# A change to a kernel

A Trainium2 kernel in raw Bass. Each change is traced through the code before it is run; then its result is given, and at the end why.

## The inputs

From the reference program:

~~~python
D_MODEL = 1024
BATCH = 1
SEQ = 256
DEPTH = 2
GRID_W = 64
CTX_LEN = 256
EPS = 1e-6
F32 = jnp.float32
MLA_HEADS = 4
MLA_Q_RANK = 256
MLA_KV_RANK = 128
MLA_NOPE = 64
MLA_ROPE = 32
MLA_V = 64
MLA_QK = MLA_NOPE + MLA_ROPE
Q_BLOCK = 128
ROPE_BASE = 10000.0
HG_HEADS = 4
HG_DK = 64
HG_DV = 64
ML_HEADS = 4
ML_DK = 64
ML_DV = 64
RT_HEADS = 4
RT_DK = 64
RT_DV = 64
CHUNK = 64
N_BRANCH = 4
BRANCH_W = 256
D_FF = 4 * D_MODEL
IN_SIZES = (
    MLA_Q_RANK, MLA_KV_RANK, MLA_ROPE,
    HG_HEADS * HG_DK, HG_HEADS * HG_DV, HG_HEADS * HG_DK, HG_HEADS * HG_DK, HG_HEADS * HG_DV,
    ML_HEADS * ML_DK, ML_HEADS * ML_DK, ML_HEADS * ML_DV, ML_HEADS * ML_DV, 4 * ML_HEADS,
    RT_HEADS * RT_DK, RT_HEADS * RT_DK, RT_HEADS * RT_DV, RT_HEADS * RT_DV,
    N_BRANCH * D_MODEL,
)
IN_WIDTH = sum(IN_SIZES)
kernel_name = 'hybrid_mla_hgrn2_mlstm_retention_dit'
~~~

The reference program's inputs, by name, type and shape:

~~~text
x: float32 [1, 256, 1024]
c: float32 [1, 1024]
ctx: float32 [1, 256, 1024]
c_ctx: float32 [1024]
w_mod: float32 [2, 1024, 6144]
b_mod: float32 [2, 6144]
norm1_g: float32 [2, 1024]
norm2_g: float32 [2, 1024]
w_in: float32 [2, 1024, 7856]
mla_qa_g: float32 [2, 256]
mla_kva_g: float32 [2, 128]
w_uq: float32 [2, 256, 384]
w_ukv: float32 [2, 128, 512]
mla_qn_g: float32 [2, 96]
mla_kn_g: float32 [2, 96]
hg_lb_raw: float32 [2, 256]
hg_norm_g: float32 [2, 64]
ml_gate_b: float32 [2, 16]
ml_norm_g: float32 [2, 64]
rt_decay_logit: float32 [2, 2, 4]
rt_norm_g: float32 [2, 64]
w_branch: float32 [2, 4, 256, 1024]
w_out: float32 [2, 1024, 1024]
w_ff1: float32 [2, 1024, 4096]
w_ff2: float32 [2, 4096, 1024]
~~~

## The kernel

This version passes the check below. Parts that the changes do not touch are left out, as marked.

~~~python
from contextlib import ExitStack
import concourse.bass as bass
from concourse import mybir
ALU = mybir.AluOpType
ACT = mybir.ActivationFunctionType
F32 = mybir.dt.float32
F32R = mybir.dt.float32r
BF16 = mybir.dt.bfloat16
U16 = mybir.dt.uint16
AX_X = mybir.AxisListType.X
P = 128
D = 1024
# ... lines 13 to 25 left out
MERGES = [(l, n, m) for l in range(DEPTH) for n in (2 - 1, 2, 3, 0) for m in range(KD)]
SLOTS = 3
SLOT = KD * 256 + 2 * 256
IN_COLS = {
    "ql": (0, 256), "kv": (256, 384), "kr": (384, 416),
    "hq": (416, 672), "hv": (672, 928), "hff": (928, 1184), "hfb": (1184, 1440), "hg": (1440, 1696),
    "mq": (1696, 1952), "mk": (1952, 2208), "mv": (2208, 2464), "mo": (2464, 2720), "mg": (2720, 2736),
# ... lines 33 to 36 left out
FILL = {
    0: [("hg", 0), ("hg", 1)],
    1: [("mq", 0)], 2: [("mq", 1)], 4: [("mk", 0)], 8: [("mk", 1)],
    16: [("mv", 0), ("mv", 1)], 32: [("mv", 2), ("mv", 3)], 64: [("mo", 0)],
    128: [("mo", 1)],
# ... lines 42 to 49 left out
    def at(self, event):
        return self.sem, self.reached.get(event, 1)
# ... lines 52 to 80 left out
PARTED = [("in", n) for n in ("hff", "hfb", "hv", "hg", "mq", "mk", "mv", "mo", "rq", "rk", "rv", "rg")]
# ... lines 82 to 87 left out
def in_parts(l, n):
    return n != ML or l == 0
def part_key(l, part):
    return (part[0], l) + part[1:]
def part_product(l, part):
    kind, j = part[0], part[-1]
    if kind == "in":
        return j, l, 3 if j in VALUES else 1
    return ("wo", l, 2 * j + 1) if kind == "out" else ("gt", l, part[1], 2 * j + 1)
# ... lines 97 to 106 left out
def ff_product(l, f, j=1):
    kind, _, b, *half = ff_block(l, f)
    return ("f1", l, 2 * b + j) if kind == "ff1" else ("f2", l, b, half[0])
def gate_blocks(l, n, js=range(4)):
    return [key for j in js for key in [("gate", l, n, j)] + extra(l, "gate", (n, j))]
def weight_plan():
    plan = []
    for l in range(DEPTH):
        for n in ("hff", "hfb", "hq", "hv", "hg", "mq", "mk", "mv", "mo", "rq", "rk", "rv", "rg"):
# ... lines 116 to 143 left out
def build(nc, io, reached):
    with ExitStack() as ctx:
# ... lines 146 to 157 left out
        SG = sb("SG", 3 * T)[:, :].rearrange("p (a t) -> p a t", a=3)
# ... lines 159 to 174 left out
        with ExitStack() as shared:
            H, OUT, ACC, arena, X, ring, crow = [shared.enter_context(nc.sbuf_tensor(name, [P, units * T + PADDED.get(name, 0)], F32))
                                  for name, units in (("H", KD), ("OUT", 4), ("ACC", KD), ("arena", 45), ("X", KD),
                                                      ("ring", SLOTS * SLOT // T), ("crow", 4))]
        parts = ctx.enter_context(nc.sbuf_tensor("parts", [P, (3 * KD + 4 + 45 + SLOTS * SLOT // T + 4) * T + sum(PADDED.values())], F32R))
# ... lines 180 to 183 left out
        X = X[:, PADDED["X"]:].rearrange("p (k t) -> p k t", k=KD)
# ... lines 185 to 238 left out
        def branch_before(n, j):
            i = PARTED.index(("gate", n, j)) - 2
            before = PARTED[i]
            return before[1:] if before[0] == "gate" else None
# ... lines 243 to 347 left out
        s_ml = signal("mixer_low")
# ... lines 349 to 359 left out
        new_last = {}
# ... lines 361 to 364 left out
        def sources(key):
            kind, l = key[0], key[1]
            if kind == "mod" and key[1:] in MIXER_DOTS + DOTS:
                n = (MIXER_DOTS + DOTS).index(key[1:])
                return [(0, 2048, io["w_mod_rows"][:, n * 2048:(n + 1) * 2048])]
            if kind == "mod":
                return [(0, 2048, io["w_mod"][:, key[2] * 2048:(key[2] + 1) * 2048])]
            if kind == "in":
                a, b = IN_COLS[key[2]]
                main = [(0, KD * (b - a), io["w_in"][l, :, KD * a:KD * b])]
                if key[2] != "mo":
# ... lines 376 to 379 left out
            if kind == "gate":
# ... lines 381 to 384 left out
            if kind == "up":
                return [(0, 768, io["w_uq"][l]), (768, 1280, io["w_ukv"][l])]
            if kind == "out":
                return [(0, 2048, io["w_out"][l, :, key[2] * 2048:(key[2] + 1) * 2048])]
            if kind == "ff1":
# ... lines 390 to 394 left out
        for n, key in enumerate(plan):
            slot_count[n % SLOTS] += 16 * len(sources(key))
            ready.append(slot_count[n % SLOTS])
        def weights(pe, key, cols=None):
            n = place[key]
            pe.wait_ge(loaded[n % SLOTS].sem, ready[n])
            return ring[:, (n % SLOTS) * SLOT:(n % SLOTS + 1) * SLOT]
        FW, BW = slice(0, 64), slice(64, P)
        def bank_of(name):
            return PS[banks.get(name, 0)]
        def read(eng, name):
            eng.wait_ge(*product.at(name))
            return bank_of(name)
        def freed(name, sig, event):
            new_frees[name] = (sig, event)
        def lgam(l, d, h):
            return sm[:, 8 * l + 4 * d + h:8 * l + 4 * d + h + 1]
        def quad(h):
            return slice(32 * h, 32 * h + 32)
        def first_key(t):
            return t // 2 * 2
        block = ctx.enter_context(nc.Block())
        @block.tensor
        def _(pe):
            turn = [0]
            holder = {}
            def bank(name, fixed=None):
                b = ROTATING + fixed if fixed is not None else turn[0] % ROTATING
                turn[0] += fixed is None
                before = holder.get(b)
                if before is not None and frees:
                    sig, event = frees[before]
                    pe.wait_ge(*signals[sig].at(event))
                holder[b] = name
                new_banks[name] = b
                return PS[b]
            def dense(name, w, cols, rhs, kt, n, m=P):
                ps = bank(name)
                for k in range(kt):
                    last = pe.matmul(ps[0:m, 0:n], w[:, k, cols:cols + m], rhs[:, k, 0:n],
                                     start=(k == 0), stop=(k == kt - 1))
                last.then_inc(*product.up(name))
            def split(l, part):
                kind, c = part[0], 256
                if kind == "in":
                    a, b = IN_COLS[part[1]]
                    c = b - a
                return [w[:, 0:KD * c].rearrange("p (k c) -> p k c", k=KD) for w in (high_of(part), low_of(l, part))]
            def parted(key, l, part, j, x_hi, x_lo, n, first=None, m=P, fixed=None):
                w_hi, w_lo = split(l, part)
                ps = bank(key, fixed)
                c = slice(j * P, j * P + m)
                for k in range(KD):
                    if j == 0 and k % 4 == 0:
                        pe.wait_ge(*s_ml.at(("w", l, part, k // 4)))
                    if first:
                        pe.wait_ge(*s_ml.at((first, l, k)))
                    hi, lo = [in_turns(x[:, k, 0:n]) for x in (x_hi, x_lo)]
                    pe.matmul(ps[0:m, 0:n], w_hi[:, k, c], hi, start=(k == 0), stop=False)
                    pe.matmul(ps[0:m, 0:n], w_hi[:, k, c], lo, start=False, stop=False)
                    last = pe.matmul(ps[0:m, 0:n], w_lo[:, k, c], hi, start=False, stop=(k == KD - 1))
                last.then_inc(*product.up(key))
            def value_step(l, name, j, k, ps):
                w_hi, w_lo = split(l, ("in", name))
                t = slice(j * P, (j + 1) * P)
                if j == 0 and k % 4 == 0:
                    pe.wait_ge(*s_ml.at(("w", l, ("in", name), k // 4)))
                hi, lo = in_turns(w_hi[:, k, :]), in_turns(w_lo[:, k, :])
                pe.matmul(ps[:, 0:256], M_HI[l][:, k, t], hi, start=(k == 0), stop=False)
                pe.matmul(ps[:, 0:256], M_HI[l][:, k, t], lo, start=False, stop=False)
                last = pe.matmul(ps[:, 0:256], M_LO[l][:, k, t], hi, start=False, stop=(k == KD - 1))
                if k == KD - 1:
                    last.then_inc(*product.up((name, l, j)))
            def proj(l, name, j):
                nt = T if l == 0 else LAT
                key = (name, l, j)
                new_last[("in", l, name)] = key
                if name in VALUES:
                    ps = bank(key)
                    for k in range(KD):
                        value_step(l, name, j, k, ps)
                else:
                    parted(key, l, ("in", name), j, M_HI[l], M_LO[l],
                           nt if name in ("hq", "hg", "mq", "mo", "rq", "rg", "ql") else T)
            def gate_products(l):
                new_last[("in", l, "mo")] = ("mgp", l)
                pe.wait_ge(*s_ml.at(("mg", l)))
                ps = bank(("mgp", l))
                for k in range(KD):
                    for x in (M_HI[l], M_LO[l]):
                        last = pe.matmul(ps[0:96, :], MG_W[:, k, :], in_turns(x[:, k, :]), start=(k == 0 and x is M_HI[l]),
                                         stop=(k == KD - 1 and x is M_LO[l]))
                last.then_inc(*product.up(("mgp", l)))
            def gate_columns(l):
                pe.wait_ge(*s_pa.at(("mgc", l)))
                ps = bank(("mg", l, 0))
                for i in range(4):
                    for r in (FW, BW):
                        last = pe.matmul(ps[r, i * 16:(i + 1) * 16], SG[64:96, 0, i * P + r.start:i * P + r.stop],
                                         tab("sel16")[64:96], start=True, stop=True)
                last.then_inc(*product.up(("mg", l, 0)))
            def rope_sum(l):
                ps = bank(("krope", l))
                for h in range(HEADS):
                    last = pe.matmul(ps[quad(h), :], tab("sel", 64), SG[0:64, 0, :], start=True, stop=True)
                last.then_inc(*product.up(("krope", l)))
            def modulate_rows(ps, w, i, first, last_one):
                for k in range(KD):
                    c = 32 * (k % 4)
                    last = pe.matmul(ps[c:c + 32, 0:256], conditions(k, i), w[:, k, :],
                                     start=(first and k < 4), stop=(last_one and k >= 4))
                return last
            def condition_rows():
                for q in range(4):
                    ps = bank(("crow", q), fixed=q - ROTATING)
                    pe.wait_ge(*s_sil.at("row"))
                    pe.matmul(ps[:, :], ones_row, crow_row[:, q * T:(q + 1) * T], start=True, stop=True)\
                        .then_inc(*product.up(("crow", q)))
            def busy(name, n):
                ps = bank(("busy",) + name, fixed=1)
                for i in range(n):
                    last = pe.matmul(ps[:, 0:256], tab("ident"), tf[:, 0:256], start=True, stop=True)
                last.then_inc(*product.up(("busy",) + name))
                new_frees[("busy",) + name] = ("product", ("busy",) + name)
            def warm(n):
                for i in range(n):
                    pe.matmul(PS[ROTATING - 1][:, 0:256], tab("ident"), tf[:, 0:256], start=True, stop=True)
            def first_rows(i):
                if i == 0:
                    pe.wait_ge(*s_sil.at("wide"))
                ps = bank(("mrow", i), fixed=-2 + i % 2)
                for x in range(2):
                    pe.wait_ge(s_first[2 * i + x].sem, 16)
                    last = modulate_rows(ps, first_block(2 * i + x), x, x == 0, x == 1)
                last.then_inc(*product.up(("mrow", i)))
            def first_columns(i):
                pe.wait_ge(*s_row.at(("row", i)))
                ps = bank(("mcol", i), fixed=1)
                for j in range(2):
                    a = 256 * (i % 2) + j * P
                    for r in (FW, BW):
                        last = pe.matmul(ps[r, 4 * j:4 * j + 4], SQ[:, 0, a + r.start:a + r.stop], tab("sel")[:, 0:4],
                                         start=True, stop=True)
                last.then_inc(*product.up(("mcol", i)))
            def first_products(l):
                tiles = [(bank((name, l, j)), name, j) for name, j in FIRST_TILES]
                if l == 0:
                    first_columns(0)
                    warm(4)
                for k in range(KD):
                    pair = k // 2 + 1 if l == 0 and k % 2 == 0 and k // 2 + 1 < FIRST else None
                    pe.wait_ge(*s_h.at(("h", l, 0, k)))
                    for ps, name, j in tiles:
                        w_hi = split(l, ("in", name))[0][:, k, j * P:(j + 1) * P]
                        if k % 4 == 0:
                            pe.wait_ge(*s_mh.at(("w", l, ("in", name), k // 4)))
                        pe.matmul(ps[:, :], w_hi, in_turns(M_HI[l][:, k, :]), start=(k == 0), stop=False)
                    for ps, name, j in tiles:
                        w_lo = split(l, ("in", name))[1][:, k, j * P:(j + 1) * P]
                        if k % 4 == 0:
                            pe.wait_ge(*s_ml.at(("w", l, ("in", name), k // 4)))
                        pe.matmul(ps[:, :], w_lo, in_turns(M_HI[l][:, k, :]), start=False, stop=False)
                    if pair:
                        first_rows(pair)
                    pe.wait_ge(*s_hl.at(("ml", l, k)))
                    for ps, name, j in tiles:
                        w_hi = split(l, ("in", name))[0][:, k, j * P:(j + 1) * P]
                        last = pe.matmul(ps[:, :], w_hi, in_turns(M_LO[l][:, k, :]), start=False, stop=(k == KD - 1))
                        if k == KD - 1:
                            last.then_inc(*product.up((name, l, j)))
                            new_last[("in", l, name)] = (name, l, j)
# ... lines 566 to 595 left out
            def merge(l, n, ms=range(KD), ahead=()):
                nt = T if l == 0 else LAT
                last_round = 1 if l == 0 else 0
                for m in ms:
# ... lines 600 to 604 left out
                    if in_parts(l, n):
# ... lines 606 to 610 left out
                    if i:
                        new_last[("gate", l, n, j)] = ("br", l, n, m)
            def branch_parted(l, n, j, i, nt):
# ... lines 614 to 618 left out
                if i == 0:
                    pe.wait_ge(*s_ml.at(("branch", l, n, j)))
                for k in range(2):
                    if i + j == 0:
                        pe.wait_ge(*s_ml.at(("out", l, n, k)))
# ... lines 624 to 735 left out
            def hgrn_values(l):
                new_last[("in", l, "rv")] = ("rv", l, 3)
# ... lines 738 to 769 left out
            def mlstm_rows(l):
                pe.wait_ge(*s_lv.at(("before", l, 1, 3)))
# ... lines 772 to 880 left out
            def mla_heads(l):
# ... lines 882 to 919 left out
                new_last[("up", l)] = ("av", l, 1)
# ... lines 921 to 976 left out
            def ff_multiply(l, f):
                nt = T if l == 0 else LAT
                kind, _, b, *half = ff_block(l, f)
                kt, width = (KD, 256) if kind == "ff1" else (16, P)
                w_hi, w_lo = [w.rearrange("p (k c) -> p k c", k=kt) for w in ff_parts(l, f)]
                x_hi, x_lo = (H_HI, H_LO) if kind == "ff1" else (HID_HI, HID_LO)
# ... lines 983 to 1010 left out
                        last = pe.matmul(ps[:, 0:nt], w_hi, in_turns(H_LO[:, k, inner(l)]), start=False, stop=(k == KD - 1))
                        if k == KD - 1:
                            last.then_inc(*product.up(ff_product(l, f, j)))
            pe.wait_ge(*s_mod.at("zero"))
            condition_rows()
            pe.wait_ge(s_tab.sem, 16)
            for l in range(DEPTH):
                nt = T if l == 0 else LAT
                rounds = range(2 if l == 0 else 1)
                norm_sum(l, 0)
                if l == 0:
                    first_rows(0)
                first_products(l)
                def fill(tiles):
                    for name, j in tiles:
                        proj(l, name, j)
                fill([("hq", 0), ("hq", 1)])
                fill([("hv", j) for j in range(4)])
                hgrn_self(l)
                fill(FILL[0])
                for L in LEVELS:
                    hgrn_level(l, L)
                    fill(FILL[L])
                hgrn_cross(l)
                fill(FILL[128])
                hgrn_far(l)
                gate_products(l)
                fill([("rq", 0), ("rq", 1)])
                gate_columns(l)
                fill([("rk", 0), ("rk", 1)])
                mlstm_rows(l)
                hgrn_values(l)
                mlstm_turn(l)
                rope_sum(l)
                for j in range(2):
                    proj(l, "rg", j)
                    if j == 0:
                        for i in range(2):
                            branch_sum(HG, l, i)
                merge(l, HG, [0, 1])
                mlstm(l)
                proj(l, "kv", 0)
                for j in range(2):
                    proj(l, "ql", j)
                for g in rounds:
                    branch_turn(ML, l, g)
                merge(l, ML, [0])
                retention_turn(l)
                mla_heads(l)
                retention(l)
                gate(l, RT, 0)
                for j in range(2):
                    branch_sum(RT, l, j)
                gate(l, RT, 1)
                mla_scores(l, 0)
                merge(l, RT, [0, 1], ahead=[(RT, 0), (RT, 1)])
                for t, (before, after) in enumerate(RT_FILL[l]):
                    merge(l, RT, before)
                    if not before:
                        gate(l, MLA, 0)
                    mla_weights(l, t)
                    merge(l, RT, after)
                    if not after:
                        gate(l, MLA, 1)
                    if t + 1 < nt // P:
                        mla_scores(l, t + 1)
                    else:
                        mla_spread(l)
                    mla_output(l, t)
                gate(l, MLA, AHEAD[l] - 1)
                merge(l, MLA, ahead=[(MLA, m) for m in range(AHEAD[l])])
                for b in range(4):
                    for j in range(2):
                        parted(("wo", l, 2 * b + j), l, ("out", b), j, A_HI[:, :, inner(l)], A_LO[:, :, inner(l)], nt,
                               "a" if b + j == 0 else None)
                    new_last[("out", l, b)] = ("wo", l, 2 * b + 1)
                norm_sum(l, 1)
                ff_first(l)
                for f in range(1, FF_STEPS):
                    if f > 1:
# ... lines 1091 to 1096 stand in the diff
                    last = blocks_last[plan[n - SLOTS]]
                    before = plan[n - SLOTS]
# ... lines 1099 to 1104 stand in the diff
                    sp.dma_start(ring[:, base + a:base + b], src).then_inc(loaded[n % SLOTS].sem, 16)
            sp.dma_start(csv, io["c"]).then_inc(s_cond.sem, 16)
            sp.dma_start(crow_row, io["c_rows"][0:1]).then_inc(s_crow_mixer.sem, 16)
            for i in range(2):
                sp.dma_start(X[:, 4 * i:4 * i + 4], io["x"][:, 4 * i:4 * i + 4]).then_inc(s_input[i].sem, 16)
            def load_first(i):
                for x in range(2):
                    a = (i + FIRST * x) * 2048
                    sp.dma_start(unit(4 * (2 * i + x), 4), io["w_mod"][:, a:a + 2048]).then_inc(s_first[2 * i + x].sem, 16)
            sp.dma_start(tf[:, :], io["tables"]).then_inc(s_tab.sem, 16)
            sp.dma_start(par[:, :], io["params"]).then_inc(s_par.sem, 16)
            load_first(0)
            for i in range(2):
                _, _, src = sources(plan[i])[0]
                sp.dma_start(ring[:, i * SLOT:i * SLOT + 1024], src[:, 0:1024]).then_inc(s_half[i].sem, 16)
            load_first(1)
            load_first(2)
            for i in range(2):
                _, _, src = sources(plan[i])[0]
                sp.dma_start(ring[:, i * SLOT + 1024:i * SLOT + 2048], src[:, 1024:2048]).then_inc(loaded[i].sem, 16)
            load_first(3)
            load(2)
            sp.dma_start(tb[:, :], io["tables16"]).then_inc(s_masks.sem, 16)
            def load_home(b):
                n = MIXER_DOTS.index((0, b)) * 2048
                sp.dma_start(home(b), io["w_mod_rows"][:, n:n + 2048]).then_inc(s_home[b].sem, 16)
            for b, pair in ((8, 1), (9, 2), (10, 2), (11, 3)):
                sp.wait_ge(*product.at(("mrow", pair)))
                load_home(b)
            for n in range(3, len(plan)):
                load(n)
                if plan[n] == ("in", 0, "mo"):
                    sp.wait_ge(*s_hl.at(("ml", 0, KD - 1)))
                    load_home(15)
                if plan[n][0] == "gate" and plan[n][2:] == (HG, 1):
                    l = plan[n][1]
                    sp.wait_ge(*product.at(("o", HG, l, 1)))
                    sp.wait_ge(*s_hd.at(("early", l, 256)))
                    sp.dma_start(RTAB, io["tables_rt"]).then_inc(s_rtab.sem, 16)
                if plan[n][:3] == ("gate", 0, MLA) and plan[n][3] < 3:
                    b = 17 + plan[n][3]
                    sp.wait_ge(*s_dot.at(("mod", 0, b - 1)))
                    load_home(b)
                if plan[n] == ff_block(0, 2):
                    sp.wait_ge(*product.at(("wo", 0, KD - 1)))
                    sp.dma_start(crow, io["c_rows"]).then_inc(s_crow.sem, 16)
                if plan[n] == ("in", 1, "hq"):
                    for i, ks in enumerate((slice(0, 6), slice(6, KD))):
                        sp.wait_ge(*s_x.at(("x", 0, 1, ks.stop - 1)))
                        sp.dma_start(io["spill"][:, ks], X[:, ks, 0:LAT]).then_inc(s_spill[i].sem, 16)
                if plan[n][0] == "gate" and plan[n][2:] == (RT, 2):
                    l = plan[n][1]
                    sp.wait_ge(*s_og.at(("og", RT, l, 1)))
                    if l:
                        for i in range(2):
                            sp.wait_ge(s_spill[i].sem, 16)
                    sp.dma_start(XR[:, :, 0:LAT] if l else XR, io["spill"] if l else io["x"]).then_inc(s_xr.sem, 16)
                    if l == 0:
                        sp.wait_ge(*product.at(("o", RT, 0, 1)))
                        sp.dma_start(unit(13, 4), io["c_rows"]).then_inc(s_crow_late.sem, 16)
                        load_home(16)
                if plan[n][0] == "up":
                    sp.wait_ge(*s_og.at(("og", HG, plan[n][1], 1)))
                    sp.dma_start(unit(27), io["tables_mla"]).then_inc(s_atab.sem, 16)
            for ks in (slice(0, 4), slice(4, 7), slice(7, KD)):
                sp.wait_ge(*s_x.at(("x", DEPTH - 1, 1, ks.stop - 1)))
                sp.dma_start(io["out"][:, ks], X[:, ks, 0:LAT]).then_inc(s_out.sem, 16)
            sp.wait_ge(s_out.sem, 3 * 16)
        @block.scalar
        def _(act):
            def square(l, w, k):
                n = T if (w == 0 or l == 0) else LAT
                if l == 0 and w == 0 and k % 4 == 0:
                    act.wait_ge(s_input[k // 4].sem, 16)
                if l > 0 or w > 0:
                    x = (l if w else l - 1, 0 if w else 1, k)
                    if k == KD - 1:
                        for s in range(n // LAT):
                            a = slice(s * LAT, (s + 1) * LAT)
                            act.wait_ge(*s_x.at(("x", *x) if (s + 1) * LAT == n else ("first", *x)))
                            act.activation(ACC[:, k, a], X[:, k, a], ACT.Square, scale=D ** -0.5)\
# ... lines 1186 to 1190 left out
            def norm(l, w):
                n = T if (w == 0 or l == 0) else LAT
                if w or l:
                    act.preload_act_table_set("natural_log_exp_and_others")
# ... lines 1195 to 1203 left out
                if l == 0 and w == 0:
                    act.preload_act_table_set("natural_log_exp_and_others")
# ... lines 1206 to 1255 left out
            def part_high(l, part):
                before = before_part(l, part) if part in PARTED else None
                if before:
                    act.wait_ge(*product.at(before))
# ... lines 1260 to 1268 left out
                if part[0] == "gate" and in_parts(l, part[1]):
# ... lines 1270 to 1272 left out
                    act.activation(branch_high(n, j), raw[:, 2048:2560].rearrange("p (k c) -> p k c", k=2), ACT.Copy)\
                        .then_inc(*s_mh.up(("branch", l, n, j)))
# ... lines 1275 to 1288 left out
            def gate_high(l):
                raw = weights(act, ("in", l, "mo"))[:, 2048:2048 + KD * 48]
                act.activation(MG_W[:, :, 64:80], raw[:, 0:KD * 16].rearrange("p (k c) -> p k c", k=KD), ACT.Copy)
                act.activation(MG_W[:, :, 0:32], raw[:, KD * 16:KD * 48].rearrange("p (k c) -> p k c", k=KD), ACT.Copy)\
                    .then_inc(*s_mh.up(("mg", l)))
            def gate_rows(l):
                ps = read(act, ("mgp", l))
                freed(("mgp", l), "projected_scalar", ("mgc", l))
# ... lines 1297 to 1327 left out
            def evac(l, name, j):
# ... lines 1329 to 1353 left out
                    ps = read(act, key)
                    last = act.activation(by_halves(LK[:, j, :]), from_turns(ps[:, :]), ACT.Copy, scale=HD ** -0.5)
                elif name == "mo":
                    ps = read(act, key)
                    last = act.activation(by_halves(LO[:, j, 0:nt]), from_turns(ps[:, 0:nt]), ACT.Sigmoid)
                elif name == "rg":
                    ps = read(act, key)
                    last = act.activation(by_halves(RG[:, j, 0:nt]), from_turns(ps[:, 0:nt]), ACT.Silu)
                else:
                    return
                freed(key, "projected_scalar", key)
                last.then_inc(*s_pa.up(key))
            def hgrn_cross(l):
                n = T if l == 0 else LAT
                for j in range(2):
                    for d in range(2):
                        ps = read(act, ("h128", l, j, d))
                        freed(("h128", l, j, d), "hgrn_cross", ("x128", l, j, d))
                        o = XP1[:, 2 * j:2 * j + 2, 0:n].rearrange("p i (g d t) -> p i g d t", d=2, t=P)[:, :, :, d, :]
                        i = ps[:, 0:n].rearrange("p (i g t) -> p i g t", i=2, t=P)
                        act.activation(o, i, ACT.Copy).then_inc(*s_hx.up(("x128", l, j, d)))
                for name, j in FILL[128]:
                    evac(l, name, j)
                part_high(l, ("in", "rq"))
                for h in range(HEADS):
                    ps = read(act, ("h256", l, h))
                    freed(("h256", l, h), "hgrn_cross", ("x256", l, h))
                    act.activation(XP2[:, h, :], ps[:, :], ACT.Copy).then_inc(*s_hx.up(("x256", l, h)))
            def branch_features(n, l):
                nt = T if l == 0 else LAT
                for j in range(2):
                    ps = read(act, ("o", n, l, j))
                    act.activation(SQ[:, j, 0:nt], ps[:, 0:nt], ACT.Square, scale=HD ** -0.5)\
                        .then_inc(*s_oa.up(("osq", n, l, j)))
                part_high(l, ("gate", HG, 0) if n == HG else next_part(("gate", RT, 0)))
                act.preload_act_table_set("natural_log_exp_and_others")
                if n == HG:
                    rope_rows(l)
                for j in range(2):
                    ps = read(act, ("os", n, l, j))
                    freed(("os", n, l, j), "branch_raw", ("oln", n, l, j))
                    act.activation(RS[:, j, 0:nt], ps[:, 0:nt], ACT.Ln, bias=tab("eps")).then_inc(*s_oa.up(("oln", n, l, j)))
                for j in range(2):
                    act.wait_ge(*s_oa.at(("oln", n, l, j)))
                    act.activation(RS[:, j, 0:nt], RS[:, j, 0:nt], ACT.Exp, scale=-0.5).then_inc(*s_oa.up(("ort", n, l, j)))
            def branch_tokens(l):
                rounds = range(2 if l == 0 else 1)
                act.wait_ge(*s_lp.at(("add", l, HEADS - 1)))
                for g in rounds:
                    src = LOT[:, 2 * g:2 * g + 2, :, :].rearrange("p s h f -> p (s h f)")
                    act.activation(SQ[:, g, :], src, ACT.Square).then_inc(*s_oa.up(("osq", ML, l, g)))
                act.preload_act_table(ACT.Sqrt)
                for g in rounds:
                    act.wait_ge(*s_ov.at(("sum", ML, l, g)))
                    act.activation(broot[:, g, :], bsum[:, g, :], ACT.Sqrt, bias=tab("eps"), scale=1.0 / HD)\
                        .then_inc(*s_oa.up(("ort", ML, l, g)))
            def gate(l, n, m):
                nt = T if l == 0 else LAT
                ps = read(act, ("gt", l, n, m))
                freed(("gt", l, n, m), "merge_gate", ("sg", l, n, m))
                i = MERGES.index((l, n, m))
                if i >= 3:
                    before = MERGES[i - 3]
                    act.wait_ge(*(s_mv.at(("mp", *before)) if before[1] == HG else s_ma.at(("acc", *before))))
                act.activation(SG[:, i % 3, 0:nt], ps[:, 0:nt], ACT.Tanh, scale=0.5).then_inc(*s_sg.up(("sg", l, n, m)))
            def merge(l, n, ms=range(KD), ahead=()):
                for m in ms:
                    if m % 2 == 0:
                        part_high(l, next_part(("gate", n, m // 2)))
                    if m not in ahead:
                        gate(l, n, m)
                    if n == MLA and m >= 2:
                        merged_high(l, [m - 2])
            def log_sigmoid_parts(a, b, src):
                act.activation(a, src, ACT.Abs).then_inc(*s_la.up(("ls", "abs", act_step[0])))
                act.wait_ge(*s_la.at(("ls", "abs", act_step[0])))
                act.activation(a, a, ACT.Exp, scale=-1.0).then_inc(*s_la.up(("ls", "exp", act_step[0])))
                act.wait_ge(*s_la.at(("ls", "exp", act_step[0])))
                last = act.activation(b, a, ACT.Ln, bias=1.0)
                act_step[0] += 1
                return last
            act_step = [0]
            def mlstm_gates(l):
                act.wait_ge(*s_pv.at(("mg", l, 0)))
                f = gates.rearrange("p s (d x h) -> p s d x h", d=2, x=2)[:, :, :, 1, :]
                act.wait_ge(*s_lv.at(("fcopy", l)))
                log_sigmoid_parts(gtmp, gtmp2, logf).then_inc(*s_la.up(("ln1p", l)))
            def swap_halves(l):
                act.wait_ge(*s_pa.at(("mk", l, 1)))
                for o, i in ((LQ2, LQ[:, :, 0:LAT]), (LK2, LK[:, :, LAT:T])):
                    for x in range(2):
                        a, b = slice(64 * x, 64 * x + 64), slice(64 - 64 * x, P - 64 * x)
                        last = act.activation(o[a], i[b], ACT.Copy)
                last.then_inc(*s_la.up(("swapped", l)))
            def mlstm(l):
                nt = T if l == 0 else LAT
                nb = 6 if l == 0 else 4
                ps = read(act, ("lm", l))
                freed(("lm", l), "mlstm_scalar", ("em", l))
                act.activation(EMT[:, 0:nt // P, :], ps[:, 0:nt // 2].rearrange("p (s g) -> p s g", g=64), ACT.Exp,
                               scale=-1.0).then_inc(*s_la.up(("em", l)))
                for h in range(HEADS):
                    for d in range(2):
                        act.wait_ge(*s_lv.at(("dist", l, h, d)))
                        act.activation(LE[d][:, 0:nb, :], LE[d][:, 0:nb, :], ACT.Exp, scale=-1.0)\
                            .then_inc(*s_la.up(("exp", l, h, d)))
                    merge(l, HG, HG_FILL[h])
            def retention_decays():
                for l in range(DEPTH):
                    act.wait_ge(*s_rv.at(("deccopy", l)))
                    log_sigmoid_parts(sm[:, 16 + 8 * l:24 + 8 * l], sm[:, 32 + 8 * l:40 + 8 * l], sm[:, 8 * l:8 * l + 8])\
                        .then_inc(*s_la.up(("rln", l)))
            def retention_decay(l, h):
                if h == 0:
                    act.wait_ge(s_rtab.sem, 16 * (l + 1))
                    act.wait_ge(*s_rv.at(("lgam", l)))
                for d, (far, e) in enumerate(((RADF, RD[h]), (RADB, RDB))):
                    if h and d:
                        act.wait_ge(*s_rp.at(("d", l, h - 1)))
                    act.activation(e, far, ACT.Exp, scale=lgam(l, d, h)).then_inc(*s_ra.up(("e", l, h, d)))
            def mla_keys(l):
                act.wait_ge(*s_og.at(("og", HG, l, 1)))
                ps = read(act, ("kv", l, 0))
                act.activation(by_halves(AKV), from_turns(ps[:, :]), ACT.Copy).then_inc(*s_aa.up(("kvc", l)))
                freed(("kv", l, 0), "mla_scalar", ("kvsq", l))
                act.activation(by_halves(SQ[:, 0, :]), from_turns(ps[:, :]), ACT.Square).then_inc(*s_aa.up(("kvsq", l)))
            def mla_latents(l):
                nt = T if l == 0 else LAT
                last_round = 1 if l == 0 else 0
                for j in range(2):
                    ps = read(act, ("ql", l, j))
                    act.activation(by_halves(AQL[:, j, 0:nt]), from_turns(ps[:, 0:nt]), ACT.Copy).then_inc(*s_aa.up(("qlc", l, j)))
                    if j:
                        act.wait_ge(*product.at(("ot", ML, l, 0)))
                    freed(("ql", l, j), "mla_scalar", ("qlsq", l, j))
                    act.activation(by_halves(QL_SQ[j][:, 0:nt]), from_turns(ps[:, 0:nt]), ACT.Square).then_inc(*s_aa.up(("qlsq", l, j)))
                retention_decay(l, 1)
                if in_parts(l, ML):
                    out_high(ML, l)
                else:
                    act.wait_ge(*s_og.at(("og", ML, l, last_round)))
                gate(l, ML, 0)
                act.preload_act_table(ACT.Sqrt)
                ps = read(act, ("kvs", l))
                freed(("kvs", l), "mla_scalar", ("kvrt", l))
                act.activation(aroot[:, 0:4], ps[:, 0:4], ACT.Sqrt, bias=tab("eps"), scale=1.0 / 128)\
                    .then_inc(*s_aa.up(("kvrt", l)))
                ps = read(act, ("qls", l))
                freed(("qls", l), "mla_scalar", ("qlrt", l))
                act.activation(aroot[:, 4:4 + nt // P], ps[:, 0:nt // P], ACT.Sqrt, bias=tab("eps"), scale=1.0 / 256)\
                    .then_inc(*s_aa.up(("qlrt", l)))
                part_high(l, next_part(("gate", ML, 0)))
                retention_decay(l, 2)
            def mla_head_norms(l):
                nt = T if l == 0 else LAT
                merge(l, ML, [1])
                for x, bs in enumerate((range(3), (2, 0, 1))):
                    n = nt if x == 0 else T
                    for b in bs:
                        if (x, b) == (1, 2):
                            act.wait_ge(*s_aa.at(("krope", l)))
                            src = KROPE
                        else:
                            act.wait_ge(*s_av.at((("aqc", "akc")[x], l, b)))
                            src = (AQ, AK)[x][:, b, 0:n]
                        act.activation(ASQ[x][b][:, 0:n], src, ACT.Square, scale=QK ** -0.5)\
                            .then_inc(*s_aa.up(("hsq", l, x, b)))
                merge(l, ML, [2])
                act.preload_act_table_set("natural_log_exp_and_others")
# ... lines 1523 to 1559 left out
            for l in range(DEPTH):
# ... lines 1561 to 1585 left out
                part_high(l, ("in", "mo"))
                gate_high(l)
                hgrn_halves(l)
                evac(l, "mo", 0)
# ... lines 1590 to 1617 left out
                for t, (before, after) in enumerate(RT_FILL[l]):
                    merge(l, RT, before)
                    if not before:
# ... lines 1621 to 1655 left out
        def _(dve):
# ... lines 1657 to 1720 left out
            def part_low(l, part, halves=range(2)):
# ... lines 1722 to 1726 left out
                for x in halves:
                    c = slice(h * x, h * (x + 1))
                    dve.wait_ge(*s_mh.at(("w", l, part, x)))
                    dve.tensor_tensor(lo[:, c], raw[:, c], hi[:, c], ALU.subtract).then_inc(*s_ml.up(("w", l, part, x)))
                if part[0] == "gate" and in_parts(l, part[1]):
                    n, j = part[1:]
                    dve.wait_ge(*s_mh.at(("branch", l, n, j)))
                    dve.tensor_tensor(branch_low(l, n, j), raw[:, 2048:2560].rearrange("p (k c) -> p k c", k=2),
                                      branch_high(n, j), ALU.subtract).then_inc(*s_ml.up(("branch", l, n, j)))
            def out_low(n, l):
                nt = T if l == 0 else LAT
                for j in range(2):
                    dve.wait_ge(*s_mh.at(("out", l, n, j)))
                    dve.tensor_tensor(OUT_LO[n][:, j, 0:nt], OUT[:, n % 2, j, 0:nt], OUT_HI[n][:, j, 0:nt], ALU.subtract)\
                        .then_inc(*s_ml.up(("out", l, n, j)))
            def gate_low(l):
                a = (place[("in", l, "mo")] % SLOTS) * SLOT + 2048
                gate, rope = [ring[:, x:y].rearrange("p (k c) -> p k c", k=KD) for x, y in
                              ((a, a + KD * 16), (a + KD * 16, a + KD * 48))]
                dve.wait_ge(*s_mh.at(("mg", l)))
                dve.tensor_tensor(MG_W[:, :, 80:96], gate, MG_W[:, :, 64:80], ALU.subtract)
                dve.tensor_tensor(MG_W[:, :, 32:64], rope, MG_W[:, :, 0:32], ALU.subtract).then_inc(*s_ml.up(("mg", l)))
            def merged_low(l, ks):
                nt = T if l == 0 else LAT
                for k in ks:
                    dve.wait_ge(*s_mh.at(("a", l, k)))
                    dve.scalar_tensor_tensor(out=by_halves(A_LO[:, k, inner(l)]), in0=from_turns(ACC[:, k, 0:nt]), scalar=0.5,
                                             in1=by_halves(A_HI[:, k, inner(l)]),
                                             op0=ALU.mult, op1=ALU.subtract)\
                        .then_inc(*s_ml.up(("a", l, k)))
            def split_low(l, f):
# ... lines 1758 to 1764 left out
                new_last[ff_block(l, f)] = ff_product(l, f) if f == 2 else (l, f, 1)
# ... lines 1766 to 1785 left out
            def mixer_dot(b):
# ... lines 1787 to 1809 left out
                new_last["mod", 0, b] = ("mod", 0, b)
                if (0, b) in SUMS:
                    dot_sums(*SUMS[0, b])
            def dot(key):
# ... lines 1814 to 1830 left out
                new_last[key] = key
# ... lines 1832 to 1848 left out
            def evac(l, name, j):
# ... lines 1850 to 1864 left out
                elif name == "mg":
# ... lines 1866 to 1933 left out
                dve.tensor_tensor(F_AT[2 * L], f[:, :, :, 0], f[:, :, :, 1], ALU.mult).then_inc(*s_hd.up(("gate", l, 2 * L)))
# ... lines 1935 to 1967 left out
            def branch_tokens(l):
# ... lines 1969 to 1984 left out
                for g in rounds:
                    a = slice(g * LAT, (g + 1) * LAT)
                    dve.wait_ge(*s_pa.at(("mo", l, 1)))
# ... lines 1988 to 1993 left out
                if in_parts(l, ML):
                    out_low(ML, l)
            def merge(l, n, ms=range(KD), parts=True):
                nt = T if l == 0 else LAT
                for m in ms:
# ... lines 1999 to 2003 left out
                    g, branch = SG[:, MERGES.index((l, n, m)) % 3, 0:nt], ps[:, 0:nt]
                    if not in_parts(l, n):
                        g, branch = from_turns(g), by_halves(branch)
                    dve.scalar_tensor_tensor(out=ACC[:, m, 0:nt] if n == HG else g, in0=g, scalar=1.0, in1=branch,
# ... lines 2008 to 2011 left out
            def mlstm_gates(l):
                g = gates.rearrange("p s (d x h) -> p s d x h", d=2, x=2)
                dve.wait_ge(*s_pv.at(("mg", l, 0)))
# ... lines 2015 to 2023 left out
                for d, seq in ((0, (2, 3, 0, 1)), (1, (3, 2, 1, 0))):
                    dve.wait_ge(*s_lv.at(("logf", l)))
                    last = dve.tensor_copy(lbefore[:, seq[1], d, :], logf[:, seq[0], d, :])
                    for i in (1, 2):
                        last.then_inc(*s_lv.up(("before", l, d, i)))
                        dve.wait_ge(*s_lv.at(("before", l, d, i)))
                        last = dve.tensor_tensor(lbefore[:, seq[i + 1], d, :], lbefore[:, seq[i], d, :],
                                                 logf[:, seq[i], d, :], ALU.add)
                    last.then_inc(*s_lv.up(("before", l, d, 3)))
# ... lines 2033 to 2225 left out
            def residual(l, product_key, event):
# ... lines 2227 to 2231 left out
                for s in range(nt // LAT):
# ... lines 2233 to 2235 left out
                    out, before = X[:, m, a], x[:, m, a]
# ... lines 2237 to 2239 left out
                    else:
                        out, before = by_halves(out), by_halves(before)
                    last = dve.scalar_tensor_tensor(out=out, in0=value, scalar=modv[:, l, 16 + 24 * w + m, s:s + 1],
                                                    in1=before, op0=ALU.mult, op1=ALU.add)
# ... lines 2244 to 2252 left out
            for l in range(DEPTH):
# ... lines 2254 to 2279 left out
                for L in LEVELS:
# ... lines 2281 to 2288 left out
                    for name in {1: ("mk",), 4: ("mv",), 16: ("mo",)}.get(L, ()):
# ... lines 2290 to 2298 left out
                for name, j in (("rq", 0), ("rq", 1), ("mg", 0)):
# ... lines 2300 to 2331 left out
                for t, (before, after) in enumerate(RT_FILL[l]):
                    merge(l, RT, before)
                    if not before:
# ... lines 2335 to 2373 left out
                for f in range(FF_STEPS):
                    kind, _, b, *half = ff_block(l, f)
                    if kind == "ff1":
# ... lines 2377 to 2381 left out
                    if kind == "ff1":
# ... lines 2383 to 2395 left out
        def _(pool):
            def merge(l, n, ms=range(KD)):
                nt = T if l == 0 else LAT
                for m in ms:
                    pool.wait_ge(*s_mv.at(("mp", l, n, m)))
                    before = MERGES[MERGES.index((l, n, m)) - KD]
                    if before[1] != HG:
                        pool.wait_ge(*s_ma.at(("acc", *before)))
# ... lines 2404 to 2453 left out
        new["block_last"], new["frees"], new["banks"] = new_last, new_frees, new_banks
# ... lines 2455 to 2503 left out
def kernel(x, c, ctx, c_ctx, w_mod, b_mod, norm1_g, norm2_g, w_in, mla_qa_g, mla_kva_g, w_uq, w_ukv,
# ... lines 2505 to 2574 left out
    def program(reached):
        nc = bacc.Bacc("TRN2", target_bir_lowering=False, num_devices=1, dynamic_dma_scratch_size=1024)
        io = {n: nc.dram_tensor(f"in_{n}", a.shape, mb.dt.from_np(a.dtype), kind="ExternalInput").ap()
              for n, a in arrays.items()}
        io["out"] = nc.dram_tensor("out_0", (P, KD, LAT), mb.dt.float32, kind="ExternalOutput").ap()
        io["spill"] = nc.dram_tensor("spilled_rows", (P, KD, LAT), mb.dt.float32, kind="Internal").ap()
# ... lines 2581 to 2588 left out
~~~

## The check

Each version is built for the chip and then run in the instruction-level simulator with its race detector on. The run must end, and the outputs must be finite and agree with the reference within bounds. A version can fail by a data race, a semaphore race, a deadlock, NaN or inf, wrong values, a read of memory that it has not written, or a refusal by the build. The simulator fills memory that was never written with NaN and refuses most reads of bytes that still belong to an earlier tile.

## Change 1, to the kernel above

~~~diff
--- before.py
+++ after.py
@@ -1091,6 +1091,13 @@
                         ff_multiply(l, f)
         @block.sync
         def _(sp):
+            def split_done(key):
+                kind, l = key[0], key[1]
+                if kind == "in":
+                    return ("mg", l) if key[2] == "mo" else ("w", l, ("in", key[2]), 1)
+                if kind == "out":
+                    return "w", l, ("out", key[2]), 1
+                return ("branch", l, key[2], key[3]) if kind == "gate" and in_parts(l, key[2]) else None
             def load(n):
                 key = plan[n]
                 if n >= SLOTS and blocks_last:
@@ -1099,6 +1106,8 @@
                     user = s_wlo if before[0] in ("ff1", "ff2") and last[0] in range(DEPTH) else product
                     if before[0] == "mod" and before[1:] in MIXER_DOTS + DOTS:
                         user = s_dot
+                    if split_done(before):
+                        user, last = s_ml, split_done(before)
                     sp.wait_ge(*user.at(last))
                 base = (n % SLOTS) * SLOT
                 for a, b, src in sources(key):
~~~

### Trace

1. Hunk 1 adds `split_done(key)` on the sync queue. It returns `("mg", l)` for "in"/"mo", `("w", l, ("in", name), 1)` for other "in" blocks, `("w", l, ("out", b), 1)` for "out", `("branch", l, n, j)` for gates with `in_parts`, else None. Hunk 2, in `load(n)`, replaces the wait that frees ring slot `n % SLOTS`: `user, last = s_ml, split_done(before)` instead of `product` at `blocks_last`. No buffer, shape or bank changes.

2. Are the event names raised? `part_low` raises `s_ml.up(("w", l, part, x))` for x = 0, 1, then `("branch", l, n, j)` for gates with `in_parts`. `gate_low` raises `("mg", l)`. The keys have the same form. For gate ML in layer 1, `in_parts` is False, so None keeps the product wait. "mod", "up", "ff1" and "ff2" also return None. The names close.

3. Can the new wait deadlock? The matmuls in `parted` wait `s_ml.at(("w", l, part, k // 4))`, so each split precedes its product. The new wait is met earlier than the old one, never later. No new cycle appears from this.

4. What did the slot wait protect? Slot bytes have these readers: ACT copying raw to high (`raw = weights(act, ...)`), DVE computing `dve.tensor_tensor(lo[:, c], raw[:, c], hi[:, c], ALU.subtract)`, and possibly PE. The DVE event for half 1 follows `s_mh.at(("w", l, part, 1))`, so ACT's and DVE's reads of raw are covered. For gates, ACT's branch copy is covered by DVE's wait on `s_mh` at `("branch", ...)`. For "mo", the gate and rope columns from 2048 are read by `gate_high` and `gate_low`, and the last of these raises `("mg", l)`. Raw readers close.

5. Does PE still read the slot after the split? `split(l, part)` returns `(high_of(part), low_of(l, part))`, and their bodies are left out. The printed signatures differ: high is found without a layer, low needs `l`. The same holds for `branch_high(n, j)` against `branch_low(l, n, j)`. A fixed or rotating scratch by part needs no `l`; a position by `place[key] % SLOTS` does, since `place` is keyed with the layer, as in `gate_low`: `(place[("in", l, "mo")] % SLOTS) * SLOT + 2048`. This points to low parts written over raw, in the ring slot.

6. Is such a view available as a PE operand? `parts` is an F32R tensor sized `(3 * KD + 4 + 45 + SLOTS * SLOT // T + 4) * T` plus padding. That is 24+4+45+15+4 = 92 units, the same total as H, OUT, ACC, arena, X, ring and crow, so it spans the ring too. The subtraction in place is elementwise: lo[c] from raw[c]. The high buffers rotate and need `product.at(before)` in `part_high`; the printed part of `part_low` has no product wait of its own, which suits an in-place result.

7. Does the passing bookkeeping agree? `new_last[("in", l, name)] = key`, `("out", l, b)` to `("wo", l, 2 * b + 1)`, and `("gate", l, n, j)` to `("br", l, n, m)` name the last matmul using each block. For ff blocks other than f == 2, `new_last[...] = (l, f, 1)` with `s_wlo` releases on a split event instead, a distinction that fits mixer low parts staying in the slot.

8. First trip: n = 3 reuses slot 0, and `before = plan[0]`, the layer 0 "hff" block by the plan's loop order. `s_ml` at `("w", 0, ("in", "hff"), 1)` is met as soon as DVE finishes columns k = 4..7. PE in `first_products` then reads `w_lo` at k = 0..7, each k behind `s_h.at(("h", l, 0, k))`, and finishes later. `sp.dma_start(ring[:, base + a:base + b], src)` into slot 0 has no wait on those matmuls.

9. Middle trip: a value block such as "hv" is streamed by `value_step` for j = 0..3. Only j = 0 waits on the split, and j = 3 reads `w_lo` long after it. Late trip: `("out", l, b)`, whose `wo` j = 1 also reads low after the event. `branch_low` is read in `branch_parted` for i = 0 and 1. None of these is ordered before the DMA.

10. Could another edge close it? Later sync waits such as `product.at(("o", HG, l, 1))` are few and much later. The Trainium skill says a DMA's semaphore waits happen on the issuing sequencer, so only sync's own waits hold the copy back; here that is the split event alone.

11. Weighing: names, raw readers and liveness hold. The low parts in the ring lose their write-after-read guard against PE. The placement is inferred from signatures and the old release events, since the bodies are not printed. The forecast is a data race between the weight DMA and PE's reads of the low part, first at slot 0.

Verdict before the run: it fails with a data race (chance of passing: 12 in 100).

### Result

The version failed with a data race.

~~~text
RaceCondition: Single-core race (core 0)
READ(parts) without proper synchronization with prior op WRITE(ring) that updates loaded0 to 32, but this READ only waited on loaded0 >= 16. The prior op is SDMA packets on HWDGE queue of SP (qSPDynamicHW) engines 0,1,2,3,4,5,6,7,8,9,10,11,12,13,14,15 (#24 on engine 0).
Prior Instruction I-10318 :  SP DMACopy wait:S[mixer_low]>=3 out=[dt.float32@ring_set:[[7680, 128], [1, 2048]]] in=[dt.float32@in_w_in_set+5376:[[62848, 128], [1, 2048]]] queue=qSPDynamicHW mode=Copy oob_is_err=True cce_op=AluOpType.bypass single_packet=False ant_dge_precooked=True  update:S[loaded0]+=16
Current Instruction I-261 :  PE Matmult out=[dt.float32@ps0_set:[[512, 128], [1, 512]]] in=[dt.float32r@parts_set+2688:[[47360, 128], [1, 256], [256, 2]], dt.float32r@parts_set+38912:[[47360, 128], [1, 128]]] start_tensor_calc=False stop_tensor_calc=False tile_size=(128, 128) tile_position=(0, 0) 
~~~

## Why change 1 failed

Another version passed the same check. Against the failing version:

~~~diff
--- before.py
+++ after.py
@@ -477,7 +477,6 @@
                     parted(key, l, ("in", name), j, M_HI[l], M_LO[l],
                            nt if name in ("hq", "hg", "mq", "mo", "rq", "rg", "ql") else T)
             def gate_products(l):
-                new_last[("in", l, "mo")] = ("mgp", l)
                 pe.wait_ge(*s_ml.at(("mg", l)))
                 ps = bank(("mgp", l))
                 for k in range(KD):
@@ -1091,13 +1090,6 @@
                         ff_multiply(l, f)
         @block.sync
         def _(sp):
-            def split_done(key):
-                kind, l = key[0], key[1]
-                if kind == "in":
-                    return ("mg", l) if key[2] == "mo" else ("w", l, ("in", key[2]), 1)
-                if kind == "out":
-                    return "w", l, ("out", key[2]), 1
-                return ("branch", l, key[2], key[3]) if kind == "gate" and in_parts(l, key[2]) else None
             def load(n):
                 key = plan[n]
                 if n >= SLOTS and blocks_last:
@@ -1106,9 +1098,9 @@
                     user = s_wlo if before[0] in ("ff1", "ff2") and last[0] in range(DEPTH) else product
                     if before[0] == "mod" and before[1:] in MIXER_DOTS + DOTS:
                         user = s_dot
-                    if split_done(before):
-                        user, last = s_ml, split_done(before)
                     sp.wait_ge(*user.at(last))
+                    if before[0] == "in" and before[2] == "mo":
+                        sp.wait_ge(*s_ml.at(("mg", before[1])))
                 base = (n % SLOTS) * SLOT
                 for a, b, src in sources(key):
                     sp.dma_start(ring[:, base + a:base + b], src).then_inc(loaded[n % SLOTS].sem, 16)
@@ -1443,6 +1435,7 @@
                 return last
             act_step = [0]
             def mlstm_gates(l):
+                act.preload_act_table_set("natural_log_exp_and_others")
                 act.wait_ge(*s_pv.at(("mg", l, 0)))
                 f = gates.rearrange("p s (d x h) -> p s d x h", d=2, x=2)[:, :, :, 1, :]
                 act.wait_ge(*s_lv.at(("fcopy", l)))
~~~

The new `user, last = s_ml, split_done(before)` frees a ring slot once DVE has made the low part. PE still reads that low part from the slot. The write I-10318 carries `wait:S[mixer_low]>=3`. Its source offset 5376 is `KD * 672`, the start of "hv", so it is plan entry 3 going into slot 0, and it takes `loaded0` from 16 to 32. I-261 is likely the "hff" `w_lo` matmul for k = 5. `parts` has 47360 - 92*512 = 256 padding columns; if these lie before the ring, slot 0 starts at 37632, and 38912 - 37632 = 1280 = 5*256. The moving offset 2688 = 128 + 5*512 fits too.

k = 5 comes first because sync waits for `("mrow", 3)` before `load(3)`. PE issues `first_rows(pair)` with pair 3 at k = 4, after the `w_lo` matmuls of k = 0..4. Those of k = 5..7 have no guard.

The repair deletes `split_done` and its override, so `sp.wait_ge(*user.at(last))` again waits for the block's last product. That cures the fault. The added "mo" wait does not bear on this pair. The deciding rule is in the message and the skill's architecture page: engines run in parallel and only semaphores order them. A chip could multiply by "hv" weights; not run there.

The trace in hindsight. The forecast was right, and so was the cause. Steps 5 and 8 decided it: low parts lie in the slot, and plan entry 3 overwrites slot 0.

Step 8 is false in "has no wait on those matmuls" for k = 0..7. `sp.wait_ge(*product.at(("mrow", pair)))` with pair 3 precedes `load(3)` and covers k = 0..4, leaving k = 5..7. Step 10 is false in "the split event alone": these earlier `mrow` waits also hold the copy back.

The placement in steps 5 to 7 was inferred from signatures and release events, since the bodies of `high_of` and `low_of` are left out. The message settles it by naming `ring` written and `parts` read. Step 9's later trips, `branch_low` among them, rest on left-out lines and stay not run.

To carry over. When a buffer's release moves from the last consumer to an earlier event, check whether that event's producer writes its result back into the same buffer, and list every wait already ahead of the refill to find which reads remain unguarded.
